# A change to a kernel

A Trainium2 kernel in Tile. Each change is traced through the code before it is run; then its result is given, and at the end why.

## The inputs

From the reference program:

~~~python
D_MODEL = 1024
BATCH = 1
SEQ = 512
DEPTH = 1
GRID_W = 64
CTX_LEN = 256
HEAD_DIM = 64
ATTN_HEADS = 8
ATTN_KV_HEADS = 2
GQA_GROUP = ATTN_HEADS // ATTN_KV_HEADS
RET_HEADS = 8
ATTN_WIDTH = ATTN_HEADS * HEAD_DIM
KV_WIDTH = ATTN_KV_HEADS * HEAD_DIM
RET_WIDTH = RET_HEADS * HEAD_DIM
MIX_WIDTH = ATTN_WIDTH + RET_WIDTH
IN_PROJ_WIDTH = ATTN_WIDTH + 2 * KV_WIDTH + 4 * RET_WIDTH
SPLITS = (ATTN_WIDTH, ATTN_WIDTH + KV_WIDTH, ATTN_WIDTH + 2 * KV_WIDTH,
          ATTN_WIDTH + 2 * KV_WIDTH + RET_WIDTH, ATTN_WIDTH + 2 * KV_WIDTH + 2 * RET_WIDTH,
          ATTN_WIDTH + 2 * KV_WIDTH + 3 * RET_WIDTH)
FFN_HIDDEN = -(-8 * D_MODEL // (3 * 256)) * 256
N_MOD = 6
QBLOCK = 128
RET_CHUNK = 128
ROPE_BASE = 10000.0
ATTN_SCALE = HEAD_DIM ** -0.5
EPS = 1e-6
N_MIXERS = 2
N_HY_LAYERS = (DEPTH + N_MIXERS - 1) // N_MIXERS
N_ML_LAYERS = DEPTH // N_MIXERS
SHORT_W = 3
HY_EMB_BANDS = 16
HY_EMB_DIM = 1 + 2 * HY_EMB_BANDS
HY_FILTER_WIDTH = 64
ML_HEADS = 4
def setup_inputs(seed=0):
    out = dict(first_inputs(seed))
    for name, value in second_inputs(seed + 1).items():
        if name != "x":
            out[name + "_2"] = value
    return out
def setup_inputs(seed=0):
    import zlib
    import numpy as np
    out = dict(_drawn_inputs(seed))
    spreads = {}
    factors = {'g_post_mix': 3.685,
     'g_pre_ffn': 2.929,
     'g_post_ffn': 3.753,
     'q_norm_g': 8.0,
     'k_norm_g': 8.0,
     'mod_b_2': 3.708,
     'norm_g_2': 8.0,
     'final_g_2': 19.845,
     'hy_b_in_2': 8.0,
     'hy_sc_b_2': 8.0,
     'hy_f_b1_2': 8.0,
     'hy_f_b2_2': 8.0,
     'hy_f_b3_2': 7.363,
     'hy_freq_2': 8.0,
     'hy_b_out_2': 200.0,
     'ffn_conv_b_2': 58.98}
    for name, (base, spread) in spreads.items():
        noise = np.random.default_rng([zlib.crc32(name.encode()), seed]).standard_normal(out[name].shape)
        drawn = base * np.exp(spread * noise) if base else spread * noise
        out[name] = jnp.asarray(drawn.astype(out[name].dtype))
    for name, factor in factors.items():
        out[name] = (out[name] * factor).astype(out[name].dtype)
    return out
~~~

## The kernel

This version passes the check below. Parts that the changes do not touch are left out, as marked.

~~~python
import math
from contextlib import ExitStack
import numpy as np
import concourse.bass as bass
from concourse import mybir
from concourse.masks import make_identity
F32 = mybir.dt.float32
F32R = mybir.dt.float32r
AF = mybir.ActivationFunctionType
ALU = mybir.AluOpType
AX = mybir.AxisListType
PSUM = bass.MemoryType.PSUM
DRAM = bass.MemoryType.DRAM
D = 1024
N = 512
NCTX = 256
KD = 8
FH = 2816
EPS = 1e-6
C1 = 6.28125
C2 = 2.0 * math.pi - C1
MAGIC = 12582912.0
PI_LO = 3.1415925
NT4 = 28
NFR = 5
FOFF = 0
FA = lambda i: 2 if i < 35 else 0
NEND = 6*17-12-70+2
NT2 = 12
PARTS1 = ((0, 6), (6, 11))
PARTS2 = ((0, 6), (6, 11))
def build(ctx, tc, d):
    nc = tc.nc
    V, A, G, PE = nc.vector, nc.scalar, nc.gpsimd, nc.tensor
    uid = [0]
    def nm(s):
        uid[0] += 1
        return f"{s}_{uid[0]}"
    const = ctx.enter_context(tc.tile_pool(name="const", bufs=1))
    tmp = ctx.enter_context(tc.tile_pool(name="tmp", bufs=2))
    dram = ctx.enter_context(tc.tile_pool(name="dram", bufs=1, space=DRAM))
    psp = ctx.enter_context(tc.tile_pool(name="psp", bufs=2, space=PSUM))
    def t4(shape, dt=F32):
        return tmp.tile(shape, dt, tag="t4", name=nm("t4"), bufs=NT4)
    def t2(shape, dt=F32):
        return tmp.tile(shape, dt, tag="t2", name=nm("t2"), bufs=NT2)
    def sm(shape, dt=F32):
        return tmp.tile(shape, dt, tag="sm", name=nm("sm"), bufs=12)
    def pa2():
        return psp.tile([128, 2, 512], F32, tag="pa", name=nm("pa"), bufs=2)
    def pb():
        return psp.tile([128, 512], F32, tag="pb", name=nm("pb"), bufs=3)
    def pg():
        return psp.tile([128, 512], F32, tag="pg", name=nm("pg"), bufs=1)
    def f(ap):
        return ap.bitcast(F32)
    def split(hi, lo, src):
        A.activation(hi, src, AF.Copy)
        V.tensor_tensor(lo, src, f(hi), op=ALU.subtract)
    def wload(view, shape, own=True):
        raw = tmp.tile(shape, F32, tag="raw", name=nm("raw"), bufs=4)
        nc.sync.dma_start(out=raw, in_=view)
        if own:
            hi = tmp.tile(shape, F32R, tag="hi", name=nm("hi"), bufs=4)
            lo = tmp.tile(shape, F32R, tag="lo", name=nm("lo"), bufs=4)
        else:
            hi, lo = t4(shape, F32R), t4(shape, F32R)
        split(hi, lo, raw)
        return hi, lo
    def mm3(ps, pairs, start=True, stop=True):
        ops = ([(a, c) for a, b, c, e in pairs] + [(a, e) for a, b, c, e in pairs]
               + [(b, c) for a, b, c, e in pairs])
        for i, (l, r) in enumerate(ops):
            PE.matmul(ps, l, r, start=start and i == 0, stop=stop and i == len(ops) - 1)
    def bcl(a, n):
        return a.rearrange("p (m o) -> p m o", o=1).to_broadcast([a.shape[0], a.shape[1], n])
    def hchunks(n):
        his, los = [], []
        for _ in range(n):
            a = t4([128, 2, 512], F32R)
            his.append(a[:, 0])
            los.append(a[:, 1])
        return his, los
    ident = const.tile([128, 128], F32, name="ident")
    make_identity(nc, ident)
    mhalf = const.tile([128, 8], F32, name="mhalf")
    G.memset(mhalf, -0.5)
    def rstd(out, ms):
        G.tensor_scalar(out, ms, 1.0, EPS, op0=ALU.mult, op1=ALU.add)
        G.tensor_tensor(out, out, mhalf[:, :out.shape[-1]], op=ALU.pow)
    tabs = {}
    def load_tabs(i0, i1):
        raws = {}
        for i in range(i0, i1):
            raws[i] = t2([128, 4, 128])
            nc.sync.dma_start(out=raws[i], in_=d["k_tab"][:, 4 * i:4 * i + 4])
        return raws
    def split_tabs(raws):
        for i, raw in raws.items():
            hl = t4([128, 2, 4, 128], F32R)
            split(hl[:, 0], hl[:, 1], raw)
            tabs[i] = hl
    def tb(i):
        return tabs[i // 4][:, 0, i % 4], tabs[i // 4][:, 1, i % 4]
    def load_tok(src, eng=None):
        t = t4([128, 1024])
        (eng or nc.sync).dma_start(out=t, in_=src)
        return t
    vrows = t2([128, 4, 128])
    nc.sync.dma_start(out=vrows, in_=d["p_rows"].rearrange("(b p) e -> p b e", p=128))
    cols = const.tile([128, 512], F32, name="cols")
# ... lines 112 to 115 left out
    def col(key, i=0, w=1):
        return cols[:, _ROWS[key] + i:_ROWS[key] + i + w]
# ... lines 118 to 120 left out
    sel12 = const.tile([12, 12, 32], F32, name="sel12")
    V.tensor_copy(sel12, ident[:12, :12].rearrange("p (a o) -> p a o", o=1).to_broadcast([12, 12, 32]))
    cm = const.tile([128, 2, 8, 32], F32, name="cm")
    V.memset(cm, 0.0)
    csl = const.tile([128, 24], F32, name="csl")
# ... lines 126 to 129 left out
    modc = const.tile([128, 2, 48], F32, name="modc")
    modcc = const.tile([128, 16], F32, name="modcc")
    msave = dram.tile([2, 12, 512], F32, name="msave")
    def fr(shape):
        return tmp.tile(shape, F32, tag="fr", name=nm("fr"), bufs=NFR)
    def mod_round(blk, r):
        w = d["w_mod"] if blk == 0 else d["mod_w_2"]
        ps = pg()
        for h in range(2):
            for k in range(8):
                o = 2048 * r + 1024 * h
                if blk + r > 0:
                    raws = [fr([128, 512]) for _ in range(2)]
                    for g in range(2):
                        nc.sync.dma_start(out=raws[g], in_=w[128 * k:128 * k + 128, o + 512 * g:o + 512 * g + 512])
                else:
                    n = 8 * h + k
                    raw = t4([128, 1024]) if n > 11 else tmp.tile([128, 1024], F32, tag=("raw", "hi", "lo")[n % 3],
                                                                  name=nm("raw"), bufs=4)
                    nc.sync.dma_start(out=raw, in_=w[128 * k:128 * k + 128, o:o + 1024])
                    raws = [raw[:, 0:512], raw[:, 512:1024]]
                for g in range(4):
                    PE.matmul(ps[32 * g:32 * g + 32, 256 * h:256 * h + 256], cm[:, blk, k],
                              raws[g // 2][:, 256 * (g % 2):256 * (g % 2) + 256], start=k == 0, stop=False,
                              tile_position=(0, 32 * g))
                if k == 7:
                    if h == 0:
                        br = fr([12, 512])
                        nc.sync.dma_start(out=br, in_=d["b_mod"] if blk == 0 else d["mod_b_2"])
                    for g in range(4):
                        PE.matmul(ps[32 * g:32 * g + 32, 256 * h:256 * h + 256], sel12[:, 4 * r + 2 * h + g // 2],
                                  br[:, 256 * (g % 2):256 * (g % 2) + 256], start=False, stop=True,
                                  tile_position=(0, 32 * g))
                if blk + r > 0 or n % 2 == 1:
                    yield
        ms = fr([128, 512])
        V.tensor_copy(ms, ps)
        pt = pg()
        for q in range(4):
            PE.transpose(pt[:, 128 * q:128 * q + 128], ms[:, 128 * q:128 * q + 128], ident)
        src = pt.rearrange("p (h q g e) -> p h g q e", h=2, q=2, g=4)
        def put(dst, j):
            for h in range(2):
                V.tensor_copy(dst[:, 8 * h:8 * h + 8].rearrange("p (g q) -> p g q", g=4), src[:, h, :, :, j])
        put(modc[:, blk, 16 * r:16 * r + 16], 0)
        if blk == 0 and r == 0:
            put(modcc, 1)
        if r > 0:
            for h in range(2):
                dst = msave[blk, 4 * r + 2 * h:4 * r + 2 * h + 2].rearrange("a (b e) -> (a b) e", b=2)
                nc.sync.dma_start(out=dst, in_=ms[0:128:32, 256 * h:256 * h + 256])
        yield
    def make_gate(blk, i, gpost):
        dst = t4([128, 1024])
        src = msave[blk, 2 * i:2 * i + 2].rearrange("a e -> (a e)")
        nc.sync.dma_start(out=dst, in_=src.partition_broadcast(128))
        if gpost is not None:
            G.tensor_tensor(dst, dst, gpost, op=ALU.mult)
        return dst
    scol = const.tile([128, 5, 8], F32, name="scol")
    def make_scale(i, sc, gk, g0=0):
        V.scalar_tensor_tensor(scol[:, i], sc, 1.0, col(gk, g0, 8), op0=ALU.add, op1=ALU.mult)
    wor = []
    def load_wor(ch2):
        t = t4([128, 2, 512])
        for h in range(2):
            src = d["hy_f_wout_2"].rearrange("k (w n) -> k w n", w=2)[:, :, 512 * ch2:512 * ch2 + 512]
            nc.sync.dma_start(out=t[64 * h:64 * h + 64], in_=src)
        wor.append(t)
# ... lines 199 to 201 left out
    negt = const.tile([128, 4], F32, name="negt")
# ... lines 203 to 207 left out
    for _ in range(6):
# ... lines 209 to 231 left out
        V.tensor_scalar(kq, kq, MAGIC, None, op0=ALU.subtract)
# ... lines 233 to 245 left out
    kspec = dram.tile([128, 4, 4, 2, 256], F32, name="kspec")
    ones = const.tile([128, 32], F32, name="ones")
    V.memset(ones, 1.0)
    FC = [0, 1, 2, 3]
    FCN = {2: 4, 3: 5}
    FS = [6, 7, 8, 9]
    FSN = {2: 10, 3: 11}
    def fwd_terms(part, name):
        base, neg = (FC, FCN) if part == 0 else (FS, FSN)
        r0 = 0 if name[0] == "P" else 1
        r1 = r0 + 2
        return [(base[r0], r0), (neg[r1] if name[1:] else base[r1], r1)]
    sinv = const.tile([128, 8], F32, name="sinv")
    f_ab, f_in = {}, {}
    def filter_in(q):
        wo = t4([128, 2, 2, 256], F32R)
        split(wo[:, 0], wo[:, 1], wor[q // 2][:, :, 256 * (q % 2):256 * (q % 2) + 256])
        win_ = t4([128, 4, 256])
        for r in range(4):
            A.activation(win_[:, r], delta[:, 256 * q:256 * q + 256], AF.Exp, scale=negt[:, r:r + 1])
        f_in[q] = wo, win_
# ... lines 267 to 300 left out
    def filter_dft(q):
        ab = f_ab.pop(q)
        kb = [t4([128, 2, 2, 256]) for _ in range(2)]
        def tr(ps, part, tpart, name):
            mm3(ps, [(tb(ti)[0], tb(ti)[1], ab[r][:, 0, part], ab[r][:, 1, part]) for ti, r in fwd_terms(tpart, name)])
        for i, (pn_, qn_) in enumerate((("P", "Q"), ("P'", "Q'"))):
            ps = pa2()
            for part in range(2):
                o = slice(256 * part, 256 * part + 256)
                tr(ps[:, 0, o], part, part, pn_)
                tr(ps[:, 1, o], part, part if i == 0 else 1 - part, qn_)
            qs_ = t2([128, 512])
            if i == 0:
                A.activation(qs_, ps[:, 1], AF.Copy)
            else:
                A.activation(qs_[:, 0:256], ps[:, 1, 0:256], AF.Copy)
                A.activation(qs_[:, 256:512], ps[:, 1, 256:512], AF.Copy, scale=-1.0)
            for n, op in enumerate((ALU.add, ALU.subtract)):
                V.tensor_tensor(kb[n][:, i].rearrange("p a e -> p (a e)"), ps[:, 0], qs_, op=op)
        for n in range(2):
            nc.sync.dma_start(out=kspec[:, q, 2 * n:2 * n + 2], in_=kb[n])
    for _ in first:
        pass
    make_scale(0, modc[:, 0, 8:16], "g_pre_mix")
    make_scale(1, modcc[:, 8:16], "g_pre_mix")
    def fillers():
        yield from mod_round(0, 1)
        yield from mod_round(0, 2)
        make_scale(2, modc[:, 0, 32:40], "g_pre_ffn")
        for r in range(3):
            yield from mod_round(1, r)
        make_scale(3, modc[:, 1, 8:16], "norm_g", 0)
        make_scale(4, modc[:, 1, 32:40], "norm_g", 8)
        yield
    filler = fillers()
    def fill(n=1):
        with tc.high_priority(offset=-FOFF):
            for _ in range(n):
                next(filler, None)
    class NormT:
        def __init__(self, scale, bias, hi, lo):
            self.scale, self.bias, self.hi, self.lo, self.xh = scale, bias, hi, lo, {}
        def tile(self, t, src, keep=True):
            ss = sm([128, 2])
            xn = t4([128, 1024]) if keep else src
            junk = tmp.tile([128, 1024], F32, tag="junk", name=nm("junk"), bufs=1)
            A.activation(junk, src, AF.Square, scale=1.0 / 32, accum_out=ss[:, 0:1])
            rstd(ss[:, 1:2], ss[:, 0:1])
            V.tensor_scalar(xn, src, ss[:, 1:2], None, op0=ALU.mult)
            self.xh[t] = xn
        def pair(self, t):
            scale, bias = self.scale, self.bias
            o = slice(128 * (t - 1), 128 * (t - 1) + 256)
            for c0 in range(0, 8, 2):
                ps = pb()
                for c in range(c0, c0 + 2):
                    for u in range(2):
                        p0 = 256 * (c - c0) + 128 * u
                        PE.transpose(ps[:, p0:p0 + 128], self.xh[t - 1 + u][:, 128 * c:128 * c + 128], ident)
                hf = t2([128, 512])
# ... lines 361 to 368 left out
    for _ in range(4):
# ... lines 370 to 382 left out
    for t in range(2):
        ntc.tile(t, tok_in["ctx", t], keep=False)
    h_hi, h_lo = hchunks(8)
    nt = NormT(scol[:, 0], modc[:, 0, 0:8], h_hi, h_lo)
    for t in range(4):
        nt.tile(t, tok_in["x", t], keep=False)
# ... lines 389 to 392 left out
    nc.sync.dma_start(out=rope, in_=d["k_rope"])
    pbc = const.tile([128, 144], F32, name="pbc")
    nc.sync.dma_start(out=pbc, in_=d["p_bcast"].partition_broadcast(128))
    qkg = pbc[:, 0:128].rearrange("p (a e) -> p a e", a=2)
    ropeg = t4([128, 2, 2, 4, 64])
    for s in range(2):
        for e in range(2):
            G.tensor_tensor(ropeg[:, s, e], rope[:, e],
                            qkg[:, s].rearrange("p (o e) -> p o e", o=1).to_broadcast([128, 4, 64]), op=ALU.mult)
    rpos = const.tile([128, 4], F32, name="rpos")
    nc.sync.dma_start(out=rpos, in_=d["k_rpos"])
    lg = const.tile([128, 2, 8], F32, name="lg")
    A.activation(lg, pbc[:, 128:144].rearrange("p (a e) -> p a e", a=2), AF.Exp)
    V.tensor_scalar(lg, lg, -1.0, None, op0=ALU.mult)
    qdec = const.tile([128, 8, 2], F32, name="qdec")
    kdec = const.tile([128, 8, 2], F32, name="kdec")
    for i in range(2):
        A.activation(qdec[:, :, i], lg[:, i], AF.Exp, scale=rpos[:, i:i + 1])
        A.activation(kdec[:, :, i], lg[:, i], AF.Exp, scale=rpos[:, 2 + i:3 + i])
    V.tensor_scalar(kdec, kdec, 0.125, None, op0=ALU.mult)
    cdec = const.tile([128, 8], F32, name="cdec")
    for i in range(2):
        s = slice(64 * i, 64 * i + 64)
        A.activation(cdec[s], lg[s, i], AF.Exp, scale=128.0)
    dm = t2([128, 4, 128])
    nc.sync.dma_start(out=dm, in_=d["k_dist"])
    mask = t4([128, 8, 128])
    for h in range(8):
        mt = t2([128, 2, 128])
        for i in range(2):
            A.activation(mt[:, i], dm[:, i], AF.Exp, scale=lg[:, i, h:h + 1])
        G.tensor_tensor(mt, mt, dm[:, 2:4], op=ALU.mult)
        G.tensor_tensor(mask[:, h], mt[:, 0], mt[:, 1], op=ALU.add)
    win = d["w_in"].rearrange("(k p) n -> p k n", p=128)
    def proj(c0, w, toks):
        out = {}
        big = [pa2(), pa2()]
        for t in toks:
            out[t] = pb() if t in ("c0", "c1") else big[t // 2][:, t % 2]
        ks = 1024 // w
        for k0 in range(0, 8, ks):
            wh, wl = wload(win[:, k0:k0 + ks, c0:c0 + w], [128, ks, w])
            for t in toks:
                xh, xl, u = (c_hi, c_lo, int(t[1])) if t in ("c0", "c1") else (h_hi, h_lo, t)
                s = slice(128 * u, 128 * u + 128)
                mm3(out[t][:, :w], [(xh[k0 + k][:, s], xl[k0 + k][:, s], wh[:, k], wl[:, k]) for k in range(ks)],
                    start=k0 == 0, stop=k0 + ks == 8)
        return out
    def stage(ps, w):
        st_ = [t4([128, 2, w]) for _ in range(2)]
        for t in ORD:
            A.activation(st_[t // 2][:, t % 2], ps[t][:, :w], AF.Copy)
        for t in range(4):
            ps[t] = st_[t // 2][:, t % 2]
    ORD = (0, 3, 1, 2)
    def rope_apply(out, src, cosb, sinb, nh):
        s3 = src.rearrange("p (h e) -> p h e", h=nh)
        bc = lambda a: a.rearrange("p (o e) -> p o e", o=1).to_broadcast([128, nh, 64])
        a = t2([128, nh, 64])
        b = t2([128, nh, 64])
        V.tensor_tensor(a, s3, bc(cosb), op=ALU.mult)
        V.tensor_tensor(b, s3, bc(sinb), op=ALU.mult)
        G.tensor_tensor(out[:, :, 0:32], a[:, :, 0:32], b[:, :, 32:64], op=ALU.subtract)
        G.tensor_tensor(out[:, :, 32:64], b[:, :, 0:32], a[:, :, 32:64], op=ALU.add)
    def T4(dst, src_of, eng=None):
        pt = pb()
        for c in range(4):
            PE.transpose(pt[:, 128 * c:128 * c + 128], src_of(c), ident)
        A.activation(dst, pt.rearrange("p (c e) -> p c e", c=4), AF.Copy)
    ALLT = ["c0", "c1", 0, 1, 2, 3]
# ... lines 463 to 468 left out
    kT = [t4([128, 4, 256]) for _ in range(2)]
# ... lines 470 to 473 left out
    kfb = {}
    cur = [None]
    def state_step(s, cf, cb):
# ... lines 477 to 486 left out
        V.tensor_tensor(dec.rearrange("p (h e) -> p h e", h=8), cur[0].rearrange("p (h e) -> p h e", h=8),
                        bcl(cdec, 64), op=ALU.mult)
        if s < 4:
            cur[0] = t2([128, 512])
            V.tensor_tensor(cur[0], dec, ps, op=ALU.add)
            A.activation(stn(s - 1)[0:64], cur[0][0:64], AF.Copy)
            A.activation(stn(4 - s)[64:128], cur[0][64:128], AF.Copy)
        else:
            V.tensor_tensor(stn(3)[0:64], dec[0:64], ps[0:64], op=ALU.add)
            V.tensor_tensor(stn(0)[64:128], dec[64:128], ps[64:128], op=ALU.add)
    for ta, tb_, steps in (("c0", "c1", (0, 1)), (0, 3, (2,)), (1, 2, (3, 4))):
        for t in (ta, tb_):
            ps = pk[t]
            kfb[t] = t4([128, 8, 2, 64])
            if t in ("c0", "c1"):
                for i in range(2):
                    V.tensor_tensor(kfb[t][:, :, i], ps.rearrange("p (h e) -> p h e", h=8), bcl(kdec[:, :, i], 64), op=ALU.mult)
            else:
                kn = t2([128, 8, 64])
                rope_apply(kn, ps, rope[:, 0, t], rope[:, 1, t], 8)
                for i in range(2):
                    G.tensor_tensor(kfb[t][:, :, i], kn, bcl(kdec[:, :, i], 64), op=ALU.mult)
                T4(kT[t // 2][:, :, 128 * (t % 2):128 * (t % 2) + 128],
                   lambda c: kn[:, 2 * c:2 * c + 2].rearrange("p h e -> p (h e)"))
        for i, s in enumerate(steps):
            state_step(s, ta if i == 0 else tb_, tb_ if i == 0 else ta)
    pq = proj(768, 512, [0, 1, 2, 3])
    stage(pq, 512)
    qn, qT, qfT = {}, {}, {}
    for t in range(4):
        qn_ = t2([128, 8, 64])
        rope_apply(qn_, pq[t], rope[:, 0, t], rope[:, 1, t], 8)
        qT[t] = t2([128, 4, 128])
        T4(qT[t], lambda c: qn_[:, 2 * c:2 * c + 2].rearrange("p h e -> p (h e)"))
        qfb = t4([128, 8, 2, 64])
        for i in range(2):
            G.tensor_tensor(qfb[:, :, i], qn_, bcl(qdec[:, :, i], 64), op=ALU.mult)
        qfT[t] = t4([128, 8, 128])
        for hh in range(2):
            T4(qfT[t][:, 4 * hh:4 * hh + 4], lambda c: qfb[:, 4 * hh + c].rearrange("p i e -> p (i e)"))
    rhl = [t4([128, 2, 4, 128], F32R) for _ in range(4)]
    r_hi = [lambda t, c=c: rhl[t][:, 0, c] for c in range(4)]
    r_lo = [lambda t, c=c: rhl[t][:, 1, c] for c in range(4)]
    pg_ = proj(2304, 512, [0, 1, 2, 3])
    sgate = [t4([128, 2, 512]) for _ in range(2)]
    for t in range(4):
        A.activation(sgate[t // 2][:, t % 2], pg_[t], AF.Silu)
    ams, pos = {}, {}
    def r_score(t):
        am = t4([128, 8, 128])
        for hh in range(2):
            pt = pb()
            for c in range(4):
                p0 = 64 * hh
                PE.matmul(pt[:, 128 * c:128 * c + 128], kT[t // 2][p0:p0 + 64, c, 128 * (t % 2):128 * (t % 2) + 128],
                          qT[t][p0:p0 + 64, c], start=True, stop=True)
            V.tensor_tensor(am[:, hh:8:2], pt.rearrange("p (c e) -> p c e", c=4), mask[:, hh:8:2], op=ALU.mult)
        ams[t] = am
    def r_out(t):
        po = pb()
        for h in range(8):
            s = slice(64 * h, 64 * h + 64)
            PE.matmul(po[:, s], ams[t][:, h], vr[t // 2][:, t % 2, s], start=True, stop=False)
            PE.matmul(po[:, s], qfT[t][:, h], stn(t)[:, s], start=False, stop=True)
        o3 = po.rearrange("p (h e) -> p h e", h=8)
        mu = sm([128, 3, 8])
        V.tensor_reduce(mu[:, 0], o3, axis=AX.X, op=ALU.add)
        V.tensor_scalar(mu[:, 0], mu[:, 0], 1.0 / 64, None, op0=ALU.mult)
        oc = t2([128, 8, 64])
        V.tensor_tensor(oc, o3, bcl(mu[:, 0], 64), op=ALU.subtract)
        sq = t2([128, 8, 64])
        A.activation(sq, oc, AF.Square, scale=0.125)
        V.tensor_reduce(mu[:, 1], sq, axis=AX.X, op=ALU.add)
        rstd(mu[:, 2], mu[:, 1])
        sg = sgate[t // 2][:, t % 2]
        G.tensor_tensor(oc, oc, bcl(mu[:, 2], 64), op=ALU.mult)
        V.tensor_tensor(sg, sg, oc.rearrange("p h e -> p (h e)"), op=ALU.mult)
    def r_trans(t):
        sg = sgate[t // 2][:, t % 2]
        pt = pb()
        for c in range(4):
            PE.transpose(pt[:, 128 * c:128 * c + 128], sg[:, 128 * c:128 * c + 128], ident)
        hl = rhl[t]
        p3 = pt.rearrange("p (c e) -> p c e", c=4)
        A.activation(hl[:, 0], p3, AF.Copy)
        V.tensor_tensor(hl[:, 1], p3, f(hl[:, 0]), op=ALU.subtract)
    akT = [[t4([128, 2, 384], F32R) for _ in range(2)] for _ in range(2)]
    av = [t4([128, 3, 2, 128], F32R) for _ in range(2)]
    pkv = proj(512, 256, ALLT)
    kvs = t4([128, 4, 256])
    for t in range(4):
        A.activation(kvs[:, t], pkv[t][:, :256], AF.Copy)
    kvc = t2([128, 2, 256])
    for i in range(2):
        A.activation(kvc[:, i], pkv[ALLT[i]][:, :256], AF.Copy)
    def akv(src, t0, n):
        k4 = src[:, :, 0:128].rearrange("p t (h e) -> p t h e", h=2)
        ss = sm([128, 2, 8])
        sq = t2([128, 4, 128])[:, 0:n]
        A.activation(sq, src[:, :, 0:128], AF.Square, scale=0.125)
        V.tensor_reduce(ss[:, 0, 0:2 * n], sq.rearrange("p t (h e) -> p (t h) e", h=2), axis=AX.X, op=ALU.add)
        rstd(ss[:, 1, 0:2 * n], ss[:, 0, 0:2 * n])
        kn = t2([128, 4, 2, 64])[:, 0:n]
        rs = ss[:, 1, 0:2 * n]
        if t0 == 0:
            V.tensor_tensor(kn, k4, qkg[:, 1].rearrange("p (t h e) -> p t h e", t=1, h=1).to_broadcast([128, n, 2, 64]),
                            op=ALU.mult)
        else:
            bc = lambda e: ropeg[:, 1, e].rearrange("p t (h e) -> p t h e", h=1).to_broadcast([128, 4, 2, 64])
            a = t2([128, 4, 2, 64])
            b = t2([128, 4, 2, 64])
            V.tensor_tensor(a, k4, bc(0), op=ALU.mult)
            V.tensor_tensor(b, k4, bc(1), op=ALU.mult)
            G.tensor_tensor(kn[:, :, :, 0:32], a[:, :, :, 0:32], b[:, :, :, 32:64], op=ALU.subtract)
            G.tensor_tensor(kn[:, :, :, 32:64], b[:, :, :, 0:32], a[:, :, :, 32:64], op=ALU.add)
        kf = t2([128, 8, 64])[:, 0:2 * n]
        V.tensor_tensor(kf, kn.rearrange("p t h e -> p (t h) e"), bcl(rs, 64), op=ALU.mult)
        for t in range(n):
            kk = t2([128, 2, 2, 2, 64], F32R)
            kt = kf[:, 2 * t:2 * t + 2]
            A.activation(kk[:, :, 0], kt.rearrange("p h (o e) -> p h o e", o=1).to_broadcast([128, 2, 2, 64]), AF.Copy)
            V.tensor_tensor(kk[:, :, 1], kt.rearrange("p h (o e) -> p h o e", o=1).to_broadcast([128, 2, 2, 64]),
                            f(kk[:, :, 0]), op=ALU.subtract)
            pt = pb()
            for g in range(2):
                for l in range(2):
                    o = 256 * g + 128 * l
                    PE.transpose(pt[:, o:o + 128], f(kk[:, g, l]).rearrange("p i e -> p (i e)"), ident)
            u = t0 + t
            for g in range(2):
                A.activation(akT[g][u // 3][:, :, 128 * (u % 3):128 * (u % 3) + 128],
                             pt[:, 256 * g:256 * g + 256].rearrange("p (l e) -> p l e", l=2), AF.Copy)
            vps = src[:, t, 128:256].rearrange("p (h e) -> p h e", h=2)
            va = av[u // 3][:, u % 3]
            A.activation(va[:, :, 0:64], vps, AF.Copy)
            V.tensor_tensor(va[:, :, 64:128], vps, f(va[:, :, 0:64]), op=ALU.subtract)
    r_score(0)
    r_score(1)
    r_out(0)
    r_score(2)
    r_out(1)
    r_score(3)
    r_out(2)
    r_trans(0)
    r_out(3)
    r_trans(1)
    akv(kvc, 0, 2)
    r_trans(2)
    akv(kvs, 2, 4)
    r_trans(3)
    fill(12)
    aqT = [t4([128, 2, 512], F32R) for _ in range(4)]
    paq = proj(0, 512, [0, 1, 2, 3])
    stage(paq, 512)
    def aq(t):
        ps = paq[t]
        ss = sm([128, 2, 8])
        sq = t2([128, 512])
        A.activation(sq, ps, AF.Square, scale=0.125)
        V.tensor_reduce(ss[:, 0], sq.rearrange("p (h e) -> p h e", h=8), axis=AX.X, op=ALU.add)
        rstd(ss[:, 1], ss[:, 0])
        qn_ = t2([128, 8, 64])
        rope_apply(qn_, ps, ropeg[:, 0, 0, t], ropeg[:, 0, 1, t], 8)
        qf = t2([128, 8, 64])
        V.tensor_tensor(qf, qn_, bcl(ss[:, 1], 64), op=ALU.mult)
        qs = t4([128, 8, 128], F32R)
        A.activation(qs[:, :, 0:64], qf, AF.Copy)
        V.tensor_tensor(qs[:, :, 64:128], qf, f(qs[:, :, 0:64]), op=ALU.subtract)
        for hh in range(2):
            pt = pb()
            for c in range(4):
                PE.transpose(pt[:, 128 * c:128 * c + 128], f(qs[:, 4 * hh + c]), ident)
            for c2 in range(2):
                A.activation(aqT[2 * hh + c2][:, :, 128 * t:128 * t + 128],
                             pt[:, 256 * c2:256 * c2 + 256].rearrange("p (c e) -> p c e", c=2), AF.Copy)
    for t in range(4):
        aq(t)
    def rowvec(key):
        t = t4([128, 1024])
        nc.sync.dma_start(out=t, in_=d[key].partition_broadcast(128))
        return t
    m_hi, m_lo = hchunks(4)
    att = {}
    steps = [(h, qh, u) for h in range(8) for qh in range(2) for u in range(2)]
    pns, pTs = {}, {}
    def a_score(h, qh, u):
        g, t = h // 4, 2 * qh + u
        s2 = pa2()
        for kh in range(2):
            for l in range(2):
                PE.matmul(s2[:, kh, 0:384], aqT[h // 2][:, h % 2, 128 * t:128 * t + 128], akT[g][kh][:, l],
                          start=l == 0, stop=l == 1)
        mx = sm([128, 4])
        V.tensor_reduce(mx[:, 0:1], s2[:, :, 0:384], axis=AX.XY, op=ALU.max)
        V.tensor_scalar(mx[:, 1:2], mx[:, 0:1], -0.125, None, op0=ALU.mult)
        pn = t4([128, 2, 384])
        A.activation(pn, s2[:, :, 0:384], AF.Exp, bias=mx[:, 1:2], scale=0.125, accum_out=mx[:, 2:3])
        V.reciprocal(mx[:, 3:4], mx[:, 2:3])
        G.tensor_scalar(pn, pn, mx[:, 3:4], 1.0, op0=ALU.mult, op1=ALU.mult)
        pns[h, qh, u] = pn
    def a_trans(h, qh, u):
        if u == 0:
            pTs[h, qh] = [[t4([128, 3, 256], F32R) for _ in range(2)] for _ in range(2)]
        pT = pTs[h, qh]
        pn = pns.pop((h, qh, u))
        for kh in range(2):
            pt = pb()
            for c in range(3):
                PE.transpose(pt[:, 128 * c:128 * c + 128], pn[:, kh, 128 * c:128 * c + 128], ident)
            p3 = pt[:, :384].rearrange("p (c e) -> p c e", c=3)
            o = slice(128 * u, 128 * u + 128)
            A.activation(pT[kh][0][:, :, o], p3, AF.Copy)
            V.tensor_tensor(pT[kh][1][:, :, o], p3, f(pT[kh][0][:, :, o]), op=ALU.subtract)
    def a_out(h, qh):
        pT = pTs.pop((h, qh))
        if h % 2 == 0 and qh == 0:
            att[h // 2] = t2([128, 512])
        po = pb()[:, 0:256]
        n = 0
        for i in range(2):
            for kc in range(6):
                PE.matmul(po, av[kc // 3][:, kc % 3, h // 4], pT[kc // 3][i][:, kc % 3], start=n == 0, stop=n == 11)
                n += 1
        lo = t2([64, 256])
        A.activation(lo, po[64:128], AF.Copy)
        V.tensor_tensor(att[h // 2][64 * (h % 2):64 * (h % 2) + 64, 256 * qh:256 * qh + 256], po[0:64], lo, op=ALU.add)
        if h % 2 == 1 and qh == 1:
            split(m_hi[h // 2], m_lo[h // 2], att.pop(h // 2))
    LAG = 2
    for i in range(len(steps) + LAG + 1):
        if i < len(steps):
            a_score(*steps[i])
        if 0 <= i - LAG < len(steps):
            a_trans(*steps[i - LAG])
        if i - LAG - 1 >= 0 and steps[i - LAG - 1][2] == 1:
            a_out(*steps[i - LAG - 1][:2])
        fill(FA(i))
    fill(NEND)
    def at(a, t):
        return a(t) if callable(a) else a[:, 128 * t:128 * t + 128]
    def out_mm(ps, w, hi, lo, k0, t, nk):
        mm3(ps, [(at(hi[k0 + k], t), at(lo[k0 + k], t), w[0][:, k], w[1][:, k]) for k in range(2)],
            start=k0 == 0, stop=k0 + 2 == nk)
    def out_load(view, k, hf):
        return wload(view[:, k:k + 2, 512 * hf:512 * hf + 512], [128, 2, 512])
    def out_part(view, hi, lo, nk, n0, finish):
        for hf in range(2):
            big = pa2()
            po = [big[:, 0], big[:, 1]]
            if hf == 0:
                big = pa2()
                po += [big[:, 0], big[:, 1]]
            else:
                po += [pb(), pb()]
            for k0 in range(0, nk, 2):
                w = out_load(view, n0 + k0, hf)
                for t in range(4):
                    out_mm(po[t], w, hi, lo, k0, t, nk)
                if k0 % 4 == 2:
                    fill(2)
            for t in range(4):
                finish(t, hf, po[t])
    def out_last(view, hi, lo, nk, n0, finish):
        po = [[pb(), pb()], [pb(), pg()]]
        for p in range(2):
            if p == 1:
                for t in range(2):
                    big = pa2()
                    po.append([big[:, 0], big[:, 1]])
            for k0 in range(0, nk, 2):
                ws = [out_load(view, n0 + k0, hf) for hf in range(2)]
                for t in (2 * p, 2 * p + 1):
                    for hf in range(2):
                        out_mm(po[t][hf], ws[hf], hi, lo, k0, t, nk)
                if p == 1 and k0 in (0, 2):
                    finish(k0 // 2, po[k0 // 2])
        for t in (2, 3):
            finish(t, po[t])
    gate = make_gate(0, 2, rowvec("g_post_mix"))
    xt = [load_tok(d["x"][128 * t:128 * t + 128]) for t in range(4)]
    f_hi, f_lo = hchunks(8)
    nt0 = NormT(scol[:, 2], modc[:, 0, 24:32], f_hi, f_lo)
    xsave = dram.tile([512, 1024], F32, name="xsave")
    def finish(t, po):
        ss = sm([128, 4])
        for h in range(2):
            junk = t2([128, 512])
            A.activation(junk, po[h], AF.Square, scale=1.0 / 32, accum_out=ss[:, h:h + 1])
        V.tensor_scalar(ss[:, 2:3], ss[:, 0:1], ss[:, 1:2], EPS, op0=ALU.add, op1=ALU.add)
        G.tensor_tensor(ss[:, 3:4], ss[:, 2:3], mhalf[:, 0:1], op=ALU.pow)
        for h in range(2):
            o = slice(512 * h, 512 * h + 512)
            g_ = t2([128, 512])
            V.scalar_tensor_tensor(g_, po[h], ss[:, 3:4], gate[:, o], op0=ALU.mult, op1=ALU.mult)
            V.tensor_tensor(xt[t][:, o], xt[t][:, o], g_, op=ALU.add)
        nc.sync.dma_start(out=xsave[128 * t:128 * t + 128], in_=xt[t])
        nt0.tile(t, xt[t])
        if t == 1:
            nt0.pair(1)
    out_last(d["w_out"].rearrange("(k p) n -> p k n", p=128), m_hi + r_hi, m_lo + r_lo, 8, 0, finish)
    def up_pair(view, c0, hi, lo, ps):
        for k0 in range(0, 8, 4):
            wh, wl = wload(view[:, k0:k0 + 4, c0:c0 + 256], [128, 4, 256])
            for i in range(2):
                s = slice(128 * i, 128 * i + 128)
                mm3(ps[i], [(wh[:, k, s], wl[:, k, s], hi[k0 + k], lo[k0 + k]) for k in range(4)],
                    start=k0 == 0, stop=k0 == 4)
            if k0 == 0:
                fill(2)
        return ps
    def up_first(view, cs, hi, lo, pss, mid):
        ws = [[wload(view[:, k0:k0 + 4, c0:c0 + 256], [128, 4, 256]) for k0 in (0, 4)] for c0 in cs]
        for th in range(2):
            o = slice(256 * th, 256 * th + 256)
            for w, ps in zip(ws, pss):
                for i in range(2):
                    s = slice(128 * i, 128 * i + 128)
                    mm3(ps[i][:, o], [(w[k // 4][0][:, k % 4, s], w[k // 4][1][:, k % 4, s], hi[k][:, o], lo[k][:, o])
                                      for k in range(8)])
            if th == 0:
                mid()
    def pairs_ps():
        big = pa2()
        return [big[:, 0], big[:, 1]], [pb(), pb()]
    def ffn(hi, lo, w_up, w_dn, act, part_done, start, finish, parts, mid):
        upv = w_up.rearrange("(k p) n -> p k n", p=128)
        dnv = w_dn.rearrange("(k p) n -> p k n", p=128)
        for part, (p0, p1) in enumerate(parts):
            nch = 2 * (p1 - p0)
            hh, hl = [], []
            for jp in range(p0, p1):
                a_, b_ = hchunks(2)
                hh += a_
                hl += b_
                cs = (FH + 256 * jp, 256 * jp)
                pss = pairs_ps()
                if jp == 0:
                    up_first(upv, cs, hi, lo, pss, mid)
                else:
                    for c0, ps in zip(cs, pss):
                        up_pair(upv, c0, hi, lo, ps)
                if jp == 0:
                    fill(4)
                for i in range(2):
                    j = 2 * jp + i
                    act(j, pss[1][i], pss[0][i], hh[j - 2 * p0], hl[j - 2 * p0])
            if part == len(parts) - 1:
                fill(99)
                start()
                out_last(dnv, hh, hl, nch, 2 * p0, finish)
            else:
                out_part(dnv, hh, hl, nch, 2 * p0, part_done)
    def act1(j, ap, bp, oh, ol):
        s = t2([128, 512])
        A.activation(s, ap, AF.Silu)
        V.tensor_tensor(s, s, bp, op=ALU.mult)
        split(oh, ol, s)
    y, un = {}, {}
    u_hi, u_lo = [], []
    nt1 = NormT(scol[:, 3], modc[:, 1, 0:8], u_hi, u_lo)
    def part1(t, hf, ps):
        if hf == 0:
            y[t] = t4([128, 1024])
        A.activation(y[t][:, 512 * hf:512 * hf + 512], ps, AF.Copy)
    def start1():
        un["gate"] = make_gate(0, 5, rowvec("g_post_ffn"))
        un["x"] = [load_tok(xsave[128 * t:128 * t + 128]) for t in range(4)]
    def finish1(t, po):
        ss = sm([128, 2])
        for h in range(2):
            o = slice(512 * h, 512 * h + 512)
            V.tensor_tensor(y[t][:, o], po[h], y[t][:, o], op=ALU.add)
        junk = tmp.tile([128, 1024], F32, tag="junk", name=nm("junk"), bufs=1)
        A.activation(junk, y[t], AF.Square, scale=1.0 / 32, accum_out=ss[:, 0:1])
        rstd(ss[:, 1:2], ss[:, 0:1])
        V.scalar_tensor_tensor(y[t], y[t], ss[:, 1:2], un["gate"], op0=ALU.mult, op1=ALU.mult)
        V.tensor_tensor(y[t], un["x"][t], y[t], op=ALU.add)
        nc.sync.dma_start(out=xsave[128 * t:128 * t + 128], in_=y[t])
        nt1.tile(t, y[t])
# ... lines 866 to 873 left out
    cbias = const.tile([128, 24], F32, name="cbias")
    V.tensor_tensor(cbias, col("sc_w", 24, 24), col("hy_b_in", 0, 24), op=ALU.mult)
    V.tensor_tensor(cbias, cbias, col("sc_b", 0, 24), op=ALU.add)
    def hy_conv(ps, cidx, out):
        pr = t2([128, 512])
        A.activation(pr, ps, AF.Identity, bias=col("hy_b_in", cidx))
        A.activation(out, ps, AF.Identity, bias=cbias[:, cidx:cidx + 1], scale=col("sc_w", 24 + cidx))
        V.scalar_tensor_tensor(out[:, 1:512], pr[:, 0:511], col("sc_w", cidx), out[:, 1:512], op0=ALU.mult, op1=ALU.add)
        V.scalar_tensor_tensor(out[:, 0:511], pr[:, 1:512], col("sc_w", 48 + cidx), out[:, 0:511], op0=ALU.mult, op1=ALU.add)
    z = {}
    def hy_z(cp):
        cs = (1024 + 256 * cp, 2048 + 256 * cp)
        pss = pairs_ps()
        if cp == 0:
            up_first(hin, cs, u_hi, u_lo, pss, lambda: nt1.pair(3))
        else:
            for c0, ps in zip(cs, pss):
                up_pair(hin, c0, u_hi, u_lo, ps)
        z[cp] = t4([128, 2, 512])
        for i in range(2):
            c = 2 * cp + i
            a_ = t2([128, 512])
            hy_conv(pss[0][i], 8 + c, a_)
            b_ = t2([128, 512])
            hy_conv(pss[1][i], 16 + c, b_)
            V.tensor_tensor(z[cp][:, i], a_, b_, op=ALU.mult)
    o_hi, o_lo = [], []
    def hy_x0(cp):
        big = pa2()
        p0 = up_pair(hin, 256 * cp, u_hi, u_lo, [big[:, 0], big[:, 1]])
        h, l = hchunks(2)
        for i in range(2):
            c = 2 * cp + i
            a_ = t2([128, 512])
            hy_conv(p0[i], c, a_)
            V.tensor_tensor(a_, a_, z[cp][:, i], op=ALU.mult)
            split(h[i], l[i], a_)
        o_hi.extend(h)
        o_lo.extend(l)
    IC0, IC1, IC2, IC2N, IC3, IS0N, IS1N, IS2, IS2N, IS3, IS3N, IC1N = range(12, 24)
    def hy_long(cb):
# ... lines 915 to 927 left out
        def trz(ps, name):
            for pt_ in range(2):
                mm3(ps[:, 256 * pt_:256 * pt_ + 256],
                    [(tb(ti)[0], tb(ti)[1], zT[0][:, r], zT[1][:, r]) for ti, r in fwd_terms(pt_, name)])
        Z = [t4([128, 2, 512]) for _ in range(2)]
# ... lines 933 to 949 left out
        Y = [t4([128, 2, 2, 256]) for _ in range(2)]
# ... lines 951 to 960 left out
        E = []
# ... lines 962 to 975 left out
        for r in (0, 2, 1, 3):
            ps = pb()[:, 0:256]
            mm3(ps, [(tb(ti)[0], tb(ti)[1], src[:, 0, a_], src[:, 1, a_]) for ti, src, a_ in terms[r]])
            A.activation(yn[r // 2][:, r % 2], ps, AF.Copy)
        for c2 in range(2):
            c = 2 * cb + c2
            pt = pb()
            for r in range(4):
                PE.transpose(pt[:, 128 * r:128 * r + 128], yn[r // 2][:, r % 2, 128 * c2:128 * c2 + 128], ident)
            zb = t2([128, 512])
            G.tensor_scalar(zb, zc[:, c2], col("hy_bias", c), 0.0, op0=ALU.mult, op1=ALU.add)
            V.scalar_tensor_tensor(zc[:, c2].rearrange("p (m r) -> p r m", r=4), pt.rearrange("p (r m) -> p r m", r=4),
                                   sinv[:, c:c + 1], zb.rearrange("p (m r) -> p r m", r=4), op0=ALU.mult, op1=ALU.add)
    hy_z(0)
    hy_z(1)
    hy_long(0)
    hy_z(2)
    hy_long(1)
    hy_z(3)
    hy_long(2)
    hy_x0(0)
    hy_long(3)
    for cp in range(1, 4):
        hy_x0(cp)
    gate1 = make_gate(1, 2, None)
    bo = rowvec("hy_b_out_2")
    G.tensor_tensor(bo, bo, gate1, op=ALU.mult)
    xt = []
    for t in range(4):
        xt.append(load_tok(xsave[128 * t:128 * t + 128]))
        G.tensor_tensor(xt[t], xt[t], bo, op=ALU.add)
    f_hi, f_lo = hchunks(8)
    nt2 = NormT(scol[:, 4], modc[:, 1, 24:32], f_hi, f_lo)
    def finish_h(t, po):
        for h in range(2):
            o = slice(512 * h, 512 * h + 512)
            g_ = t2([128, 512])
            V.tensor_tensor(g_, po[h], gate1[:, o], op=ALU.mult)
            V.tensor_tensor(xt[t][:, o], xt[t][:, o], g_, op=ALU.add)
        nt2.tile(t, xt[t])
        if t == 1:
            nt2.pair(1)
    out_last(d["hy_w_out_2"].rearrange("(k p) n -> p k n", p=128), o_hi, o_lo, 8, 0, finish_h)
    def cw(tap, j):
        i = 22 * tap + j
        return col("conv_w", i) if i < 99 else col("conv_w2", i - 99)
    def act2(j, ap, gp, oh, ol):
        acc = t2([128, 512])
        A.activation(acc, gp, AF.Identity, bias=col("conv_b", j), scale=cw(4, j))
        a3 = acc.rearrange("p (r c) -> p r c", r=8)
        g3 = gp.rearrange("p (r c) -> p r c", r=8)
# ... lines 1027 to 1036 left out
        V.tensor_tensor(acc, acc, ap, op=ALU.mult)
# ... lines 1038 to 1040 left out
    def part2(t, hf, ps):
        o = slice(512 * hf, 512 * hf + 512)
        g_ = t2([128, 512])
        V.tensor_tensor(g_, ps, gate2[:, o], op=ALU.mult)
        G.tensor_tensor(xt[t][:, o], xt[t][:, o], g_, op=ALU.add)
    def finish2(t, po):
        for h in range(2):
            o = slice(512 * h, 512 * h + 512)
            g_ = t2([128, 512])
            V.tensor_tensor(g_, po[h], gate2[:, o], op=ALU.mult)
            V.tensor_tensor(xt[t][:, o], xt[t][:, o], g_, op=ALU.add)
        ss = sm([128, 2])
        junk = t4([128, 1024])
        A.activation(junk, xt[t], AF.Square, scale=1.0 / 32, accum_out=ss[:, 0:1])
        rstd(ss[:, 1:2], ss[:, 0:1])
        V.scalar_tensor_tensor(junk, xt[t], ss[:, 1:2], fg, op0=ALU.mult, op1=ALU.mult)
        nc.sync.dma_start(out=d["out"][128 * t:128 * t + 128], in_=junk)
    ffn(f_hi, f_lo, d["ffn_w_up_2"], d["ffn_w_down_2"], act2, part2, lambda: None, finish2, PARTS2, lambda: nt2.pair(3))
def _constants():
# ... lines 1060 to 1069 left out
    pos = np.concatenate([t[:, None], np.cos(bw), -np.sin(bw)], -1).astype(f4)
# ... lines 1071 to 1076 left out
    C, S = [], []
# ... lines 1078 to 1093 left out
_ROWS = {
# ... lines 1095 to 1097 left out
_SHAPES = {
# ... lines 1099 to 1130 left out
def kernel(**inputs):
# ... lines 1132 to 1136 left out
    for name, a in arrays.items():
        d[name[3:]] = nc.dram_tensor(name, a.shape, mybir.dt.from_np(a.dtype), kind="ExternalInput").ap()
    d["out"] = nc.dram_tensor("out_0", (N, D), F32, kind="ExternalOutput").ap()
# ... lines 1140 to 1144 left out
~~~

## The check

Each version is built for the chip and then run in the instruction-level simulator with its race detector on. The run must end, and the outputs must be finite and agree with the reference within bounds. A version can fail by a data race, a semaphore race, a deadlock, NaN or inf, wrong values, a read of memory that it has not written, or a refusal by the build. The simulator fills memory that was never written with NaN and refuses most reads of bytes that still belong to an earlier tile. Tile gives a tile its slot at its first write; tiles of one tag take their slots in the order in which the code first writes them, while other ready work may be reordered; a deadlock over slots is found when the kernel is built.

## Change 1, to the kernel above

~~~diff
--- before.py
+++ after.py
@@ -24,8 +24,8 @@
 NT4 = 28
 NFR = 5
 FOFF = 0
-FA = lambda i: 2 if i < 35 else 0
-NEND = 6*17-12-70+2
+NF1 = 17 * 3 - 12
+FH_ = 4
 NT2 = 12
 PARTS1 = ((0, 6), (6, 11))
 PARTS2 = ((0, 6), (6, 11))
@@ -534,13 +534,14 @@
     ams, pos = {}, {}
     def r_score(t):
         am = t4([128, 8, 128])
+        pts = [pb(), pb()]
+        for c in range(4):
+            for hh in range(2):
+                p0 = 64 * hh
+                PE.matmul(pts[hh][:, 128 * c:128 * c + 128], kT[t // 2][p0:p0 + 64, c, 128 * (t % 2):128 * (t % 2) + 128],
+                          qT[t][p0:p0 + 64, c], start=True, stop=True, tile_position=(p0, 0))
         for hh in range(2):
-            pt = pb()
-            for c in range(4):
-                p0 = 64 * hh
-                PE.matmul(pt[:, 128 * c:128 * c + 128], kT[t // 2][p0:p0 + 64, c, 128 * (t % 2):128 * (t % 2) + 128],
-                          qT[t][p0:p0 + 64, c], start=True, stop=True)
-            V.tensor_tensor(am[:, hh:8:2], pt.rearrange("p (c e) -> p c e", c=4), mask[:, hh:8:2], op=ALU.mult)
+            V.tensor_tensor(am[:, hh:8:2], pts[hh].rearrange("p (c e) -> p c e", c=4), mask[:, hh:8:2], op=ALU.mult)
         ams[t] = am
     def r_out(t):
         po = pb()
@@ -720,8 +721,7 @@
             a_trans(*steps[i - LAG])
         if i - LAG - 1 >= 0 and steps[i - LAG - 1][2] == 1:
             a_out(*steps[i - LAG - 1][:2])
-        fill(FA(i))
-    fill(NEND)
+        fill(NF1 * (i + 1) // 35 - NF1 * i // 35)
     def at(a, t):
         return a(t) if callable(a) else a[:, 128 * t:128 * t + 128]
     def out_mm(ps, w, hi, lo, k0, t, nk):
@@ -742,8 +742,6 @@
                 w = out_load(view, n0 + k0, hf)
                 for t in range(4):
                     out_mm(po[t], w, hi, lo, k0, t, nk)
-                if k0 % 4 == 2:
-                    fill(2)
             for t in range(4):
                 finish(t, hf, po[t])
     def out_last(view, hi, lo, nk, n0, finish):
@@ -791,8 +789,6 @@
                 s = slice(128 * i, 128 * i + 128)
                 mm3(ps[i], [(wh[:, k, s], wl[:, k, s], hi[k0 + k], lo[k0 + k]) for k in range(4)],
                     start=k0 == 0, stop=k0 == 4)
-            if k0 == 0:
-                fill(2)
         return ps
     def up_first(view, cs, hi, lo, pss, mid):
         ws = [[wload(view[:, k0:k0 + 4, c0:c0 + 256], [128, 4, 256]) for k0 in (0, 4)] for c0 in cs]
@@ -825,13 +821,10 @@
                 else:
                     for c0, ps in zip(cs, pss):
                         up_pair(upv, c0, hi, lo, ps)
-                if jp == 0:
-                    fill(4)
                 for i in range(2):
                     j = 2 * jp + i
                     act(j, pss[1][i], pss[0][i], hh[j - 2 * p0], hl[j - 2 * p0])
             if part == len(parts) - 1:
-                fill(99)
                 start()
                 out_last(dnv, hh, hl, nch, 2 * p0, finish)
             else:
@@ -986,17 +979,12 @@
             G.tensor_scalar(zb, zc[:, c2], col("hy_bias", c), 0.0, op0=ALU.mult, op1=ALU.add)
             V.scalar_tensor_tensor(zc[:, c2].rearrange("p (m r) -> p r m", r=4), pt.rearrange("p (r m) -> p r m", r=4),
                                    sinv[:, c:c + 1], zb.rearrange("p (m r) -> p r m", r=4), op0=ALU.mult, op1=ALU.add)
-    hy_z(0)
-    hy_z(1)
-    hy_long(0)
-    hy_z(2)
-    hy_long(1)
-    hy_z(3)
-    hy_long(2)
-    hy_x0(0)
-    hy_long(3)
-    for cp in range(1, 4):
-        hy_x0(cp)
+    order = [(hy_z, 0), (hy_z, 1), (hy_long, 0), (hy_z, 2), (hy_long, 1), (hy_z, 3), (hy_long, 2), (hy_x0, 0), (hy_long, 3),
+             (hy_x0, 1), (hy_x0, 2), (hy_x0, 3)]
+    for fn, i in order:
+        fn(i)
+        fill(FH_)
+    fill(99)
     gate1 = make_gate(1, 2, None)
     bo = rowvec("hy_b_out_2")
     G.tensor_tensor(bo, bo, gate1, op=ALU.mult)
~~~

### Trace

1. The hunks in order.
 - Constants: `FA` and `NEND` go; `NF1 = 17 * 3 - 12` (39) and `FH_ = 4` come.
 - `r_score`: two `pb()` tiles up front, `c` outer and `hh` inner, and `tile_position=(p0, 0)`. Touches tag `pb` (3 banks), `kT`, `qT`, `am`.
 - Attention loop: `fill(NF1 * (i + 1) // 35 - NF1 * i // 35)` replaces `fill(FA(i))`; `fill(NEND)` goes.
 - `out_part`, `up_pair`, `ffn`: `fill(2)`, `fill(2)`, `fill(4)` and `fill(99)` go.
 - Hyena sequence: same twelve calls in the same order, with `fill(FH_)` after each and `fill(99)` at the end. Fills touch tags `pg` and `fr`, and `modc`, `msave`, `scol`.

2. Operands of `r_score`. `kT[...][p0:p0 + 64, c, ...]` and `qT[t][p0:p0 + 64, c]` have K = 64 from partition 0 or 64, and the output has 128 partitions from 0. The Trainium skill's TensorE page says the row position must match where the operands start in SBUF and the column position where the output starts in PSUM. (0, 0) and (64, 0) match both.

3. Could two row tiles now share a bank while both run? The PSUM page warns that two TensorE writes from different row tiles of one tiling mode into one bank × quadrant collide. For `hh` = 0 every write goes to `pts[0]`, and for `hh` = 1 to `pts[1]`. These are two live tiles of 128 × 512 fp32, 2 KiB per partition, one bank each. For c = 0 the columns are 0:128 of each bank, for c = 2 256:384, for c = 3 384:512. Within one `r_score` call no bank receives both rows, so within a call this closes. Each 128-column product is one matmul with `start=True, stop=True`, so a cleared bit cannot spoil an unfinished sum.

4. Slots of `pb`, three buffers. `r_score(0)` first writes slots 0 and 1, `r_score(1)` takes slot 2 and then slot 0 once the first `V.tensor_tensor` has read it. Of the matmuls, that read needs only the four of `hh` = 0, all issued earlier. `r_out(0)` takes the next freed slot. With three buffers the newcomer can take the slot of an earlier call's tile, whose reader depends on matmuls written before the newcomer, so no cycle forms.

5. Length of the filler. In `mod_round`, `if blk + r > 0 or n % 2 == 1: yield` yields at each of 2 × 8 trips for the rounds used in `fillers`, and the last `yield` makes 17. Rounds (0,1), (0,2), (1,0), (1,1), (1,2) give 85. `make_scale(3, ...)` and `make_scale(4, ...)` follow round (1,2), and then one yield: they are issued by the 86th `next`.

6. Count in the old code. 12 before `aqT`, then 35 trips × 2 = 70, then `NEND` = 102 − 12 − 70 + 2 = 22: 104 in all, so the filler was drained before the first `out_last`. The constant's 6 × 17 is simply more than the 86 needed, so the counts agree.

7. Count in the new code. `steps` has 8 × 2 × 2 = 32 entries and `LAG + 1` is 3, so the loop has 35 trips. Trip 0 fills 39 // 35 − 0 = 1, trip 17 fills 702 // 35 − 663 // 35 = 20 − 18 = 2, trip 34 fills 39 − 37 = 2. The sum is 39. With the earlier 12 the filler stands at 51, the last yield of round (1,0). `make_scale(2, ...)` was issued by the 35th `next`, so `nt0` finds `scol[:, 2]` written.

8. Could a half-finished round hold the single `pg` bank when `out_last` asks for `[pb(), pg()]`? At 51 both the `ps` and the `pt` of round (1,0) have been read by the `V.tensor_copy` lines. No fill happens until the hyena part, so the first two `out_last` calls find the bank free. The third follows `fill(99)`. None of the printed hyena lines uses `pg`. This closes.

9. Gates through `msave`. `make_gate(0, 2, ...)` reads rows 4:6 of block 0, from round (0,1); `make_gate(0, 5, ...)` reads rows 10:12, from round (0,2). Both rounds end by the 34th `next`. `make_gate(1, 2, None)` reads rows of round (1,1), finished by the fifth `fill(FH_)`. All have writers before them.

10. `scol[:, 3]` and `scol[:, 4]` now come late: who writes them before the first read? After `order[0]` the filler stands at 55, after `order[8]` (`hy_long`, 3) at 51 + 36 = 87. The 86th `next` therefore falls in the ninth `fill(FH_)`. `nt2` takes `scol[:, 4]` after that, which is safe.

11. `nt1 = NormT(scol[:, 3], modc[:, 1, 0:8], u_hi, u_lo)` is different. `order[0]` is `hy_z(0)`, whose `up_first(hin, cs, u_hi, u_lo, pss, lambda: nt1.pair(3))` calls `pair` at `th == 0`, with the filler still at 51. `pair` starts with `scale, bias = self.scale, self.bias`. Its arithmetic lines are left out, as are those after `nt1.tile(t, y[t])`; the name `scale` is bound there for use in them. The bias is good: `put(modc[:, blk, 16 * r:16 * r + 16], 0)` of round (1,0) wrote it.

12. Does any printed line write `scol[:, 3]` earlier? `make_scale(0, ...)`, `make_scale(1, ...)` and `make_scale(2, ...)` write the other columns only. `scol` is allotted once in `const`, with no memset in print. The removed `fill(99)` in `ffn` would have issued `make_scale(3, ...)`, and so would the earlier drain; both are gone. The fillers' body is not in the diff, so index 3 still waits for rounds (1,1) and (1,2).

13. Could dependency tracking repair this? It orders a read after writes issued before it in the code. Here the write comes later, so Tile holds the write behind the read, not the reverse. The tile already has its slot from `make_scale(0, ...)`, so the read itself proceeds, on eight columns never written. `high_priority` cannot put the later write in front either. The fault exists on every schedule.

14. Weighing. The paired matmuls, the bank split, the `pg` slot and the gates close. The certain fault is the `nt1` scale, read around 35 filler steps before it is written. The forecast is a read of never-written SBUF in `scol[:, 3]`, which the simulator's fill makes NaN, so NaN is the nearest other label.

Verdict before the run: it reads memory that it has not written, or goes out of bounds (chance of passing: 4 in 100).

### Result

The version read memory that it had not written, or went out of bounds.

~~~text
RuntimeError: Attempt to read data for sbuf tensor scol_97 (id: 16) accessed memory that's uninitialized
~~~

## Trying a fix

Steps 11 and 12 found this: `scol_97` is the `scol` tile, read through `nt1` before column group 3 is written. The repair must issue `make_scale(3, ...)` between round (1,0), complete at filler count 51, and `nt1.pair`. Placing it beside `nt1` opens no further round.

~~~diff
--- before.py
+++ after.py
@@ -330,5 +330,4 @@
         for r in range(3):
             yield from mod_round(1, r)
-        make_scale(3, modc[:, 1, 8:16], "norm_g", 0)
         make_scale(4, modc[:, 1, 32:40], "norm_g", 8)
         yield
@@ -837,4 +836,5 @@
     y, un = {}, {}
     u_hi, u_lo = [], []
+    make_scale(3, modc[:, 1, 8:16], "norm_g", 0)
     nt1 = NormT(scol[:, 3], modc[:, 1, 0:8], u_hi, u_lo)
     def part1(t, hf, ps):
~~~

The scale now reads `modc[:, 1, 8:16]`, which `put` wrote during the 51st `next`, and is written before any use of `nt1`. No yield is added or lost, so `pg` stays free for `out_last`, and `make_scale(4, ...)` still comes with the 86th. What remains is a fault that the first one hid: the left-out hyena lines now run between filler rounds. That risk is small, since the build ended. Chance of passing: 91 in 100.

The patched version passed the check.

The run confirms that scale 3 is written before its use and that no fault hidden behind it shows in the simulator; the patched version was not run on a chip. The patch cures the fault and gives up only the late issue of one small instruction. The forecast's "between filler rounds" is inexact: `fill(FH_)` moves the count from 51 to 55, inside round (1,1), so hyena lines run with a round open.

## Why change 1 failed

The deciding rule comes from the code and from how Tile orders accesses: a read waits only for writes already issued in code order, so a write issued later waits behind the read. Before the change, 12 + 70 + 22 = 104 fills covered the 86 needed before `nt1` was used, and `fill(99)` in `ffn` stood behind them. A chip would be harmed too: by the code, the norm would be scaled with whatever those eight columns held.

The trace in hindsight. The forecast was right, by the right cause. Steps 10 to 13 decided it: the 86th `next` falls in the ninth `fill(FH_)`, while the filler stands at 51 when `nt1.pair(3)` is called. Recounted: 17 × 5 + 1 = 86; 39 × 18 // 35 = 20 and 39 × 17 // 35 = 18; 51 + 36 = 87; 86 − 51 = 35.

Step 11 rested on the left-out body of `pair` and the lines after `nt1.tile(t, y[t])`, and said so. The message confirms that `scol` was read unwritten, but not which `pair` call did it. The patched version keeps the paired matmuls of `r_score` and the spread fills, and it passed, which agrees with steps 3, 4 and 8 in the simulator. The row tiles' behaviour on a chip was not run.

To carry over. When work issued by a generator is spread later, recount how many `next` calls precede each consumer of a value it writes, including values written only after several rounds, because Tile orders a read only after writes already issued.
